# A change to a kernel

A Trainium2 kernel in raw Bass. Each change is traced through the code before it is run; then its result is given, and at the end why.

## The inputs

From the reference program:

~~~python
D_MODEL = 2048
BATCH = 1
SEQ = 256
DEPTH = 1
DEC_BATCH = 8
DEC_SEQ = 16
PAST_LEN = 128
CHUNK = 64
Q_BLOCK = 128
SPARSE_Q_BLOCK = CHUNK
MLA_HEADS = D_MODEL // 256
MLA_NOPE = 128
MLA_ROPE = 64
MLA_V = 128
KV_LORA = 512
DSA_HEADS = D_MODEL // 256
DSA_HEAD_DIM = 128
IDX_HEADS = 16
IDX_DIM = 64
TOPK_MAX = 256
N_BUCKETS = 32
MAX_DISTANCE = 128
ROPE_THETA = 10000.0
EPS = 1e-6
WIDTH_A = MLA_HEADS * MLA_V
WIDTH_B = DSA_HEADS * DSA_HEAD_DIM
MIX_WIDTH = WIDTH_A + WIDTH_B
IN_SPLITS = (MLA_HEADS * (MLA_NOPE + MLA_ROPE), KV_LORA, MLA_ROPE, WIDTH_A,
             WIDTH_B, WIDTH_B, WIDTH_B, IDX_HEADS * IDX_DIM, IDX_DIM, IDX_HEADS, WIDTH_B)
IN_WIDTH = sum(IN_SPLITS)
kernel_name = "hybrid_mla_dsa_streaming_step"
_drawn_inputs = setup_inputs
def setup_inputs(seed: int = 0) -> dict:
    key = jax.random.key(seed)
    ks = jax.random.split(key, 24)
    nrm = lambda k, shape, s=1.0: jax.random.normal(k, shape, jnp.float32) * s
    return {
        "x_prompt": nrm(ks[0], (BATCH, SEQ, D_MODEL)),
        "x_sample": nrm(ks[1], (DEC_BATCH, DEC_SEQ, D_MODEL)),
        "cache_mla_ckv": nrm(ks[2], (DEPTH, DEC_BATCH, PAST_LEN, KV_LORA)),
        "cache_mla_krope": nrm(ks[3], (DEPTH, DEC_BATCH, PAST_LEN, MLA_ROPE)),
        "cache_dsa_k": nrm(ks[4], (DEPTH, DEC_BATCH, PAST_LEN, DSA_HEADS, DSA_HEAD_DIM)),
        "cache_dsa_v": nrm(ks[5], (DEPTH, DEC_BATCH, PAST_LEN, DSA_HEADS, DSA_HEAD_DIM)),
        "cache_idx_k": nrm(ks[6], (DEPTH, DEC_BATCH, PAST_LEN, IDX_DIM)),
        "c_prompt": nrm(ks[7], (BATCH, D_MODEL)),
        "c_sample": nrm(ks[8], (DEC_BATCH, D_MODEL)),
        "w_ada": nrm(ks[9], (DEPTH, D_MODEL, 3 * D_MODEL), 0.5 * D_MODEL ** -0.5),
        "b_ada": nrm(ks[10], (DEPTH, 3 * D_MODEL), 0.02),
        "ln_gain": 1.0 + nrm(ks[11], (DEPTH, D_MODEL), 0.02),
        "w_in": nrm(ks[12], (DEPTH, D_MODEL, IN_WIDTH), D_MODEL ** -0.5),
        "mla_kv_gain": 1.0 + nrm(ks[13], (DEPTH, KV_LORA), 0.02),
        "w_uk": nrm(ks[14], (DEPTH, MLA_HEADS, MLA_NOPE, KV_LORA), KV_LORA ** -0.5),
        "w_uv": nrm(ks[15], (DEPTH, MLA_HEADS, MLA_V, KV_LORA), KV_LORA ** -0.5),
        "rel_bias": nrm(ks[16], (N_BUCKETS, DSA_HEADS), 0.5),
        "out_gain_a": 1.0 + nrm(ks[17], (DEPTH, WIDTH_A), 0.02),
        "out_gain_b": 1.0 + nrm(ks[18], (DEPTH, WIDTH_B), 0.02),
        "w_out": nrm(ks[19], (DEPTH, MIX_WIDTH, D_MODEL), MIX_WIDTH ** -0.5),
        "final_gain": 1.0 + nrm(ks[20], (D_MODEL,), 0.02),
    }
def setup_inputs(seed=0):
    import zlib
    import numpy as np
    out = dict(_drawn_inputs(seed))
    spreads = {}
    factors = {'mla_kv_gain': 7.98,
     'out_gain_a': 156.158,
     'out_gain_b': 162.162,
     'final_gain': 23.331,
     'cache_mla_ckv': 8.0,
     'cache_mla_krope': 8.0}
    for name, (base, spread) in spreads.items():
        noise = np.random.default_rng([zlib.crc32(name.encode()), seed]).standard_normal(out[name].shape)
        drawn = base * np.exp(spread * noise) if base else spread * noise
        out[name] = __import__('jax').numpy.asarray(drawn.astype(out[name].dtype))
    for name, factor in factors.items():
        out[name] = (out[name] * factor).astype(out[name].dtype)
    return out
~~~

## The kernel

This version passes the check below. Parts that the changes do not touch are left out, as marked.

~~~python
from contextlib import ExitStack
import numpy as np
import concourse.bass as bass
from concourse import mybir
F32 = mybir.dt.float32
F32R = mybir.dt.float32r
ALU = mybir.AluOpType
ACT = mybir.ActivationFunctionType
AX = mybir.AxisListType
P = 128
D = 2048
KT = D // P
NT = 3
TOK = NT * P
SEQ, DB, DS, PAST = 256, 8, 16, 128
HEADS, HD, ROPE, LORA = 8, 128, 64, 512
CB = LORA // P
# ... lines 18 to 49 left out
    for kind in ("qi", "qb", "gb"):
# ... lines 51 to 54 left out
CHUNKS = chunks()
# ... lines 56 to 61 left out
    kind, j, per = CHUNKS[c][:3]
    column = PIECES[j][0] if kind == "gp" else j
    if kind in ("ga", "gp") and column < 3 and k < 1:
        return range(int(4 * k), int(4 * k) + 2)
    return range(per * k, per * (k + 1))
CHUNK_OF = {ch[:2]: c for c, ch in enumerate(CHUNKS)}
# ... lines 68 to 94 left out
UNITS = units()
FIRST_UNIT = {ch[:2]: UNITS.index((c, unit_ks(ch)[0])) for c, ch in enumerate(CHUNKS)}
def rings():
    slots, before, counts, last = [], [], [0, 0], {}
    for u, (c, _) in enumerate(UNITS):
# ... lines 100 to 112 left out
        at = order.index(u)
# ... lines 114 to 127 left out
LAST_UNIT = {ch[:2]: UNITS.index((c, unit_ks(ch)[-1])) for c, ch in enumerate(CHUNKS)}
# ... lines 129 to 144 left out
    out, before, ring = [], [], 0
    for kind, j, _, nb in CHUNKS:
        if kind in ADA:
# ... lines 148 to 150 left out
        elif (kind, j) in (("ga", 0), ("ga", 2)):
# ... lines 152 to 156 left out
        elif kind in ("qi", "qb", "gb"):
# ... lines 158 to 162 left out
        before.append([sum(x.count(b) for x in out) for b in mine])
        out.append(mine)
    return out, before
# ... lines 166 to 172 stand in the diff
ROUNDS = [(1, 3 * n, 3) for n in range(2)] + [(1, 6, 2)]
ROUNDS += [(0, 3 * n, 3) for n in range(2)] + [(0, 6, 2)] + [(2, 0, 3), (2, 3, 2)]
def plan():
    rows = [[] for _ in UNITS]
    def put(u, *steps):
        rows[u] += steps
    def run(u, kind, n, stride=1):
        for i in range(n):
            rows[u + stride * i].append((kind, i))
    put(0, ("xsq", 0), ("xsq", 1), ("xsq", 2), ("xr", 0), ("xs", 0), ("xs", 1), ("xs", 2))
    u = LAST_UNIT["gp", 1]
# ... lines 184 to 207 left out
    run(u + 2, "kiT", NT)
    run(u + 1, "rq", NT)
    run(u + 2, "qrT", 2)
    put(u + 4, ("qrsT", 0))
    u += 5
    for h in range(HEADS + 1):
        if h < HEADS:
            put(max(u + h - 4, LAST_UNIT["m1", 0] + 5), ("ld_ukT", h))
            put(u + h, ("uks", h))
        if h:
# ... lines 218 to 234 stand in the diff
    put(u, ("krc", 0))
    u += HEADS // 2
    put(u - 1, ("ld_ckT", 0), ("ld_ck", 0), ("ld_ckT", 1), ("ld_ck", 1), ("ld_ck", 2))
    put(u + 1, ("st", 0))
    u += 2
    for n in range(DB + 3):
        if n == 1 or 3 <= n < DB + 2:
            put(u + n, ("sp", max(n - 2, 0)))
        if n >= 3:
            put(u + n, ("so", n - 3))
# ... lines 245 to 299 left out
        for kind, lag in (("dsoT", 3), ("dsp", 1), ("dso", 2), ("ds", 0), ("ks", -1)):
# ... lines 301 to 313 left out
        for kind, lag in (("dp", 0), ("dt", 1), ("dv", 2)):
# ... lines 315 to 337 left out
        for kind, i in row:
# ... lines 339 to 345 left out
USES = uses()
# ... lines 347 to 349 left out
def packed_units(w_ada, w_in, w_out):
# ... lines 351 to 354 left out
    for u, (c, k) in enumerate(UNITS):
        kind, j = CHUNKS[c][:2]
# ... lines 357 to 375 left out
        elif kind in ("m0", "m1"):
            for h in range(4):
                c0 = QA0 + 192 * (h + 4 * (kind == "m1")) + P
                dst[:, :, ROPE * h:ROPE * (h + 1)] = w_in[:, ks, c0:c0 + ROPE]
            c0 = KR0 if kind == "m0" else KI0
            dst[:, :, 256:n] = w_in[:, ks, c0:c0 + n - 256]
        elif kind == "qn":
            for h in range(2):
                c0 = QA0 + 192 * (2 * j + h)
# ... lines 385 to 412 left out
def program(nc, i, o, ctx):
# ... lines 414 to 445 left out
    def at(name, kib, shape, dt=F32):
        off = u0 + int(kib * 1024)
        assert off + 4 * int(np.prod(shape[1:])) <= 229344, name
        return nc.alloc_sbuf_tensor_at(name, shape, dt, offset=off)
    wuvT = at("wuvT", 0, [P, CB, HEADS * HD])
# ... lines 451 to 469 left out
    qnT = at("qnT", 16, [P, HEADS, TOK])
    qrT = at("qrT", 28, [P, 4, SEQ])
    qrsT = at("qrsT", 33, [P, DB, HEADS, DS])
    ckv_hi, ckvT = at("ckv_hi", 37, [P, CB, SEQ], F32R), at("ckvT", 41, [P, CB, P])
    ckv_lo = at("ckv_lo", 70, [P, CB, SEQ], F32R)
    wuv_hi = [at(f"wuv_hi{q}", kib, [P, HEADS * HD], F32R) for q, kib in enumerate((82, 86, 90, 62))]
    wuv_lo = at("wuv_lo", 0, [P, CB, HEADS * HD], F32R)
    wuk_hi = [at(f"wuk_hi{n}", kib, [P, CB, HD], F32R) for n, kib in enumerate((74, 95.5))]
    wuk_lo = at("wuk_lo", 66, [P, 2, CB, HD], F32R)
    krT = [at("krT0", 43, [P, TOK]), at("krT1", 94, [P, TOK])]
    kiT = at("kiT", 44.5, [P, TOK])
    knT = at("knT", 46, [P, HEADS, SEQ])
    vm = at("vm", 54, [P, 2, HEADS * HD])
    wuk = at("wuk", 62, [P, 2, LORA])
# ... lines 484 to 489 stand in the diff
    qlT = at("qlT", 46, [P, CB, DB, P])
    ckvc = at("ckvc", 16, [P, 4, LORA])
    cnew, cnew_r = at("cnew", 24, [P, 2, LORA]), at("cnew_r", 94, [P, LORA], F32R)
    pnew_r = at("pnew_r", 96, [P, 2, P], F32R)
    ckvcT = at("ckvcT", 62, [P, 3, CB, NKEY])
# ... lines 495 to 536 left out
    bank = {n: nc.alloc_psum_tensor(f"bank{n}", [P, 512], F32) for n in "STO"}
# ... lines 538 to 545 left out
    def sem(name):
        if name not in sems:
            sems[name] = ctx.enter_context(nc.semaphore(name))
        return sems[name]
    raw_loaded = [sem(f"raw_loaded{n}") if n < RAW or n % 2 == 0 else None for n in range(RAW + ARAW)]
    hi_ready, lo_ready, unit_used = sem("hi_ready"), sem("lo_ready"), sem("unit_used")
    proj_free = [sem(f"proj_free{n}") for n in range(NPB + 3)]
    full = {b: sem(f"bank_{b}_full") for b in "STO"}
    free = {b: sem(f"bank_{b}_free") for b in "STO"}
# ... lines 555 to 583 left out
    def filled(eng, kind, n, b=None):
        b = b or STEP_BANKS[kind][-1]
        eng.wait_ge(full[b], USES[kind, n, b] + 1)
    def emptied(eng, kind, n, b=None):
        b = b or STEP_BANKS[kind][-1]
        eng.wait_ge(free[b], USES[kind, n, b] + 1)
    def moved(eng, kind, j):
        c = CHUNK_OF[kind, j]
        for b, before in zip(BANKS[c], BEFORE[c]):
            eng.wait_ge(proj_free[b], before + 1)
# ... lines 594 to 601 left out
    def _(sp):
        def x_load(t):
            sp.dma_start(x_sb[:, t, :], x_rows[0][:, t] if t < 2 else x_rows[1]).then_inc(sem(f"x_in{t}"), 16)
        x_load(0)
        sp.dma_start(c_cols[:], i["c_turned"]).then_inc(sem("c_in"), 16)
        sp.dma_start(eye_gains[:], i["eye_gains"]).then_inc(sem("eye_in"), 16)
        x_load(1)
        x_load(2)
        for u in LOADS:
# ... lines 611 to 613 left out
            if kind in ADA:
                second = UNITS.index((c, k + 1))
                if SLOT_BEFORE[second] is not None:
                    sp.wait_ge(unit_used, SLOT_BEFORE[second] + 1)
# ... lines 618 to 620 left out
            if SLOT_BEFORE[u] is not None:
                sp.wait_ge(unit_used, SLOT_BEFORE[u] + 1)
            w = width(u)
            sp.dma_start(raw_of(u)[:, 0:w], i["units"][PLAIN_OF[u], :, 0:w]).then_inc(raw_loaded[slot], 16)
        for t in range(NT - 1):
            for name, cols in (("y_lo", slice(0, D // 2)), ("y_hi", slice(D // 2, D))):
                sp.wait_ge(sem(name), t + 1)
                sp.dma_start(out_rows["y"][0][:, t, cols], res[:, t, cols]).then_inc(sem("y_out"), 16)
        for name, count, c0 in (("y_hi", NT, D // 2), ("y_lo", NT, 0), ("y_hi", NT + 1, 1536)):
            sp.wait_ge(sem(name), count)
            sp.dma_start(out_rows["y"][1][:, c0:c0 + 512], res[:, NT - 1, c0:c0 + 512]).then_inc(sem("y_out"), 16)
        sp.wait_ge(sem("y_out"), 16 * 2 * (NT + 1))
    @block.gpsimd
    def _(pool):
# ... lines 635 to 683 left out
            filled(pool, "xS", 5)
            load(kvg[:], bass.AP(i["mla_kv_gain"].tensor, 0, [[0, P], [1, LORA]]), "kvg_in")
        def ld_uvT(q):
# ... lines 687 to 693 stand in the diff
                filled(pool, "qrsT", 0)
            if h >= 2:
# ... lines 696 to 701 stand in the diff
        def ld_krc(_):
            filled(pool, "mp", HEADS - 1)
            load(krcT[0:ROPE, :, 0:P], i["krope_t"], "krcT_in")
        def ld_ckT(b):
            if b == 0:
                filled(pool, "qk", HEADS - 1)
            if b >= 3:
                filled(pool, "ss", b - 3)
# ... lines 710 to 778 left out
        def yh(n):
# ... lines 780 to 783 left out
            nc.gpsimd.tensor_tensor(hT_lo[:, n, :], src[:, n % 8, :], hT_hi[:, n, :].bitcast(F32),
                                    ALU.subtract).then_inc(sem("hT_ready"), 1)
        def st_gate(j):
            moved(pool, "gate", j)
            for g in range(4):
                c0 = 1024 * j + 256 * g
                pool.dma_start(gate_d[:, c0:c0 + 256], modA[32 * g:32 * g + 9, j, :]).then_inc(gate_out, 16)
# ... lines 791 to 804 left out
        for u, (c, k) in enumerate(UNITS):
            kind, j = CHUNKS[c][:2]
            if last_unit(u) and (kind, j) in staged_count:
                moved(pool, kind, j)
                if kind in ("kb", "vb"):
                    cols = slice(512 * j, 512 * (j + 1))
# ... lines 811 to 824 left out
    def _(act):
# ... lines 826 to 831 left out
        def copy(out, in_, scale=1.0, func=ACT.Copy, **kw):
            return nc.scalar.activation(out, in_, func, scale=scale, **kw)
# ... lines 834 to 846 left out
        def evict(c, u):
# ... lines 848 to 859 left out
            for n, b in enumerate(BANKS[c]):
# ... lines 861 to 871 left out
                elif kind in ("m0", "m1"):
                    h0, c0, w = (0, 0, 64) if kind == "m0" else (4, 64, 80)
# ... lines 874 to 902 left out
        def xS(n):
            t, g = (2 * n + 1) % NT, (2 * n + 1) // NT
            filled(act, "xS", n)
            copy(xsT[:, 4 * g:4 * g + 4, P * t:P * (t + 1)],
                 bank["S"][:].rearrange("p (k q) -> p k q", q=P)).then_inc(free["S"], 1)
# ... lines 908 to 945 left out
                copy(ckvT[:], turned).then_inc(free["T"], 1)
        def uks(h_):
# ... lines 948 to 954 stand in the diff
                act.wait_ge(sem("ckvn_ready"), NT)
            if q == 2:
# ... lines 957 to 963 stand in the diff
                act.wait_ge(sem("krT_zero"), 1)
            for a in range(2):
                r = slice(ROPE * a, ROPE * (a + 1))
                copy(krT[a][r, P * t:P * (t + 1)], bank["S"][r, 0:P])
            copy(kiT[:, P * t:P * (t + 1)], bank["S"][:, P:2 * P]).then_inc(free["S"], 1)
        def qrT_(t):
            filled(act, "qrT", t, "T")
            copy(qrT[:, :, P * t:P * (t + 1)], bank["T"][:].rearrange("p (k q) -> p k q", q=P),
                 scale=MLA_SCALE).then_inc(free["T"], 1)
        def qrsT_(n):
            for g, b in enumerate("TO"):
                filled(act, "qrsT", n, b)
                for hh in range(4):
                    ins = copy(qrsT[0:ROPE, :, 4 * g + hh, :],
# ... lines 978 to 986 stand in the diff
                                           ACT.Exp, bias=stat[:, 32 + 2 * e + s0:33 + 2 * e + s0],
                                           accum_out=stat[:, 36 + 2 * e + s0:37 + 2 * e + s0])
# ... lines 989 to 992 left out
        def mp(h_):
            prompt_exp(h_, "mp")
        def dp(h_):
            prompt_exp(h_, "dp")
        def prompt_T(kind, h_):
# ... lines 998 to 1004 stand in the diff
            act.wait_ge(sem(kind + "_max"), b + 1)
            e = b % 2
            expo(e, [(0, NKEY, 0)], bank["S"][:, 0:NKEY]).then_inc(free["S"], 1)
        def ss(b):
            sample_exp("ss", b)
        def ds(b):
            act.wait_ge(sem("ds_max"), b + 1)
            expo(b % 2, [(0, NKEY, 0)]).then_inc(sem("ds_exp"), 1)
# ... lines 1013 to 1019 stand in the diff
                filled(act, "so", b - 1)
            copy(cnew_r[:], cnew[:, b % 2, :]).then_inc(sem("cnew_rounded"), 1)
        def dsp(b):
            filled(act, "dsp", b, "T")
            copy(probsT[:, b % 2, 0:P], bank["T"][:, P:2 * P])
# ... lines 1025 to 1045 left out
        def ysq(g):
# ... lines 1047 to 1059 left out
        def ip(n):
# ... lines 1061 to 1065 left out
        def is_(n):
# ... lines 1067 to 1070 left out
            for a, name in enumerate("ST"):
                filled(act, "is", n, name)
                nc.scalar.activation(rls[:, n % 4, a, :], bank[name][:, 0:NKEY], ACT.Relu).then_inc(free[name], 1)
        def kl(t):
            filled(act, "kl", t, "T")
            copy(kT[:, 0:4, P * t:P * (t + 1)],
# ... lines 1077 to 1083 stand in the diff
        def y_lo(t):
            act.wait_ge(sem("frstd"), t + 1)
            step = 512 if t == NT - 1 else D // 2
            for c0 in range(0, D // 2, step):
                part = res[:, t, c0:c0 + step]
                copy(part, part, scale=stat[:, 48 + t:49 + t]).then_inc(sem("y_lo"), 1)
# ... lines 1090 to 1134 left out
    def _(dve):
# ... lines 1136 to 1141 left out
        V = nc.vector
        def split(u):
# ... lines 1144 to 1150 left out
            V.tensor_tensor(w_lo[:, SLOT[u], 0:w], raw_of(u)[:, 0:w], high(u)[:, 0:w].bitcast(F32),
                            ALU.subtract).then_inc(lo_ready, 1)
# ... lines 1153 to 1173 left out
        def modT_(n):
            filled(dve, "modT", n)
            w, k0 = (2, 2 * n) if n < 2 else (MQ, MQ * (n - 1))
            part = modT[:, :, k0:k0 + w, :]
# ... lines 1178 to 1180 left out
                ins = V.tensor_tensor(part[:, a], bank["O"][:, 32 * w * a:32 * w * (a + 1)].rearrange("p (k j) -> p k j", j=32)[:, :, 0:9],
                                      b_cols[:, a].unsqueeze(2).broadcast_to([P, w, 9]), ALU.add)
# ... lines 1183 to 1187 left out
        def h(m):
# ... lines 1189 to 1191 left out
            if m == 0:
                for kt in range(2):
# ... lines 1194 to 1197 left out
                    cols = slice(512 * kt, 512 * (kt + 1))
                    V.tensor_tensor(w_lo[:, SLOT[FIRST], cols], raw_of(FIRST)[:, cols], high(FIRST)[:, cols].bitcast(F32),
                                    ALU.subtract).then_inc(lo_ready, 1)
                    dve.wait_ge(chain, links[0])
                    dve.wait_ge(sem("hT_hi_ready"), kt + 1)
                    V.tensor_tensor(hT_lo[:, kt, 0:SEQ], h_first[:, kt, :], hT_hi[:, kt, 0:SEQ].bitcast(F32),
                                    ALU.subtract).then_inc(sem("hT_ready"), 1)
            smp = xsT[:, 2 * m:2 * m + 2, SEQ:TOK].rearrange("p k (b t) -> p k b t", t=DS)
            for a, op in ((1, ALU.mult), (0, ALU.add)):
                cols = modT[:, a, 2 * m:2 * m + 2, 1:9].unsqueeze(3).broadcast_to([P, 2, DB, DS])
# ... lines 1208 to 1211 left out
        def hl(m):
            pair = slice(2 * m, 2 * m + 2)
            dve.wait_ge(sem("hT_hi_ready"), 2 * m + 2 + MORE)
            cols = slice(0 if m else SEQ, TOK)
            V.tensor_tensor(hT_lo[:, pair, cols], xsT[:, pair, cols], hT_hi[:, pair, cols].bitcast(F32),
                            ALU.subtract).then_inc(sem("hT_ready"), 2 if m else 1)
# ... lines 1218 to 1226 left out
        def ckT(t):
            if t < 2:
                dve.wait_ge(sem("ckv_hi_ready"), t + 1)
                rows = slice(P * t, P * (t + 1))
# ... lines 1231 to 1243 stand in the diff
                t = [a.rearrange("p (t h e) -> p t h e", t=src.shape[1], e=32) for a in t]
            else:
                t = [a.rearrange("p (h e) -> p h e", e=32) for a in t]
            lo_, hi_ = (Ellipsis, slice(0, 32)), (Ellipsis, slice(32, 64))
# ... lines 1248 to 1251 left out
            V.tensor_tensor(out[..., 0:32], t[0], t[1], ALU.subtract)
            return V.tensor_tensor(out[..., 32:64], t[2], t[3], ALU.add)
        def rk(_):
# ... lines 1255 to 1259 left out
            V.memset(krT[1][0:ROPE, :], 0.0)
            V.memset(qrsT[ROPE:P].rearrange("p b h t -> p (b h t)"), 0.0).then_inc(sem("krT_zero"), 1)
            link(rotate(krd[:, :, 0, :], misc[:, :, 0:ROPE], cossin[:, 0], cossin[:, 1], NT * 32))
# ... lines 1263 to 1268 left out
            rotate(qro[:, t], qrr[:, t], bc[0], bc[1], HEADS * 32).then_inc(sem("rq_ready"), 1)
            dve.wait_ge(sem("rq_ready"), t + 1)
# ... lines 1271 to 1276 stand in the diff
            for p0, w, s0 in ((0, P, 0), (P, 2 * P, 1)):
                ins = V.tensor_tensor_reduce(probs[:, e, p0:p0 + w], bank["S"][:, p0:p0 + w], mask(p0, w), 1.0,
                                             -BIG, ALU.add, ALU.max, stat[:, 40 + 2 * e + s0:41 + 2 * e + s0])
            ins.then_inc(free["S"], 1)
            dve.wait_ge(free["S"], USES[kind, h_, "S"] + 1)
# ... lines 1282 to 1291 left out
        def mp(h_):
# ... lines 1293 to 1299 left out
        def dp(h_):
# ... lines 1301 to 1308 left out
        def mv(h_):
            filled(dve, "mv", h_, "O")
            V.tensor_copy(o_aT[:, h_, 0:SEQ], bank["O"][:, 0:SEQ]).then_inc(free["O"], 1)
        def dv(h_):
            filled(dve, "dv", h_, "O")
            V.tensor_copy(o_bT[:, h_, 0:SEQ], bank["O"][:, 0:SEQ]).then_inc(free["O"], 1)
        def ql(h_, kind="ql", b="O"):
            filled(dve, kind, h_, b)
            V.tensor_copy(qlT[:, :, :, DS * h_:DS * (h_ + 1)],
                          bank[b][:].rearrange("p (k b t) -> p k b t", k=CB, t=DS)).then_inc(free[b], 1)
        def qk(h_):
            ql(h_, "qk", "T")
        def w1(_):
            split(SECOND)
        def krc_(_):
            V.memset(krcT[ROPE:P].rearrange("p b s -> p (b s)"), 0.0)
            V.memset(probs[:, :, 2 * P:3 * P], 0.0)
            V.tensor_copy(krcT[0:ROPE, :, P:NKEY],
                          krT[0][0:ROPE, SEQ:TOK].rearrange("p (b t) -> p b t", t=DS)).then_inc(sem("krc_new"), 1)
        def st(b):
# ... lines 1329 to 1334 left out
        def sample_max(kind, b):
            filled(dve, kind, b, "S")
            e = b % 2
            if kind == "ss":
                V.tensor_reduce(stat[:, 32 + 2 * e:33 + 2 * e], bank["S"][:, 0:NKEY], AX.X, ALU.max,
                                negate=True).then_inc(sem("ss_max"), 1)
                dve.wait_ge(free["S"], USES["ss", b, "S"] + 1)
            else:
                V.tensor_tensor_reduce(probs[:, e, 0:NKEY], bank["S"][:, 0:NKEY], comb[:, b, :], 1.0, -BIG, ALU.add,
                                       ALU.max, stat[:, 40 + 2 * e:41 + 2 * e]).then_inc(free["S"], 1)
                dve.wait_ge(free["S"], USES["ds", b, "S"] + 1)
# ... lines 1346 to 1350 left out
            if kind == "ss":
# ... lines 1352 to 1359 left out
        def ss(b):
            sample_max("ss", b)
# ... lines 1362 to 1368 stand in the diff
            dve.wait_ge(sem("cnew_rounded"), b + 1)
            V.tensor_tensor(cnew_r[64:P, :], cnew[64:P, b % 2, :], cnew_r[64:P, :].bitcast(F32),
                            ALU.subtract).then_inc(sem("cnew_split"), 1)
        def so(b):
            filled(dve, "so", b, "O")
            V.tensor_copy(qlT[:, :, b, :], bank["O"][:].rearrange("p (k q) -> p k q", k=CB)).then_inc(free["O"], 1)
        def oa(n):
            filled(dve, "oa", n, "O")
# ... lines 1377 to 1384 left out
        def ysq(g):
# ... lines 1386 to 1394 left out
        def yh(n):
# ... lines 1396 to 1399 left out
            V.tensor_tensor(hT_lo[:, n, :], o_bT[:, n % 8, :], hT_hi[:, n, :].bitcast(F32),
                            ALU.subtract).then_inc(sem("hT_ready"), 1)
# ... lines 1402 to 1409 left out
        def kic_(_):
            V.tensor_copy(kicT[:, :, P:NKEY],
                          kiT[:, SEQ:TOK].rearrange("p (b t) -> p b t", t=DS)).then_inc(sem("kic_new"), 1)
        def ip(n):
# ... lines 1414 to 1433 left out
                V.tensor_copy(idx[:, 2, 0:NKEY], bank["O"][:, 0:NKEY]).then_inc(free["O"], 1)
# ... lines 1435 to 1464 left out
        def dsoT(b):
            filled(dve, "dsoT", b)
            dst = o_bT[:, :, SEQ + DS * b:SEQ + DS * (b + 1)].rearrange("p (g m) t -> p m g t", m=2)
            for m in range(2):
                own = bank["S"][:, P * m:P * (m + 1)].rearrange("p (g q) -> p g q", q=32)[:, :, DS * m:DS * (m + 1)]
                ins = V.tensor_copy(dst[:, m], own)
            ins.then_inc(free["S"], 1)
        def dsn(n):
            emptied(dve, "dsoT", DB - 1)
            filled(dve, "dsn", n)
# ... lines 1475 to 1481 stand in the diff
        link(V.memset(stat[:], 0.0))
        V.memset(stat[:, 62:63], EPS).then_inc(sem("stat_set"), 1)
# ... lines 1484 to 1494 left out
        def last_tile(u, b):
            t = NT - 1
            for half in range(2):
                c0 = 1536 + 256 * half
# ... lines 1499 to 1516 left out
        for u, (c, k) in enumerate(UNITS):
# ... lines 1518 to 1541 left out
            if kind == "wo":
                cols = slice(512 * j, 512 * (j + 1))
# ... lines 1544 to 1573 left out
    def _(pe):
        mm, tr = nc.tensor.matmul, nc.tensor.transpose
        def take(kind, n, b):
            if USES[kind, n, b]:
                pe.wait_ge(free[b], USES[kind, n, b])
            return bank[b]
        def products(u):
# ... lines 1581 to 1605 left out
            if kind in WHOLE:
                pe.wait_ge(raw_loaded[SLOT[own_load(u)]], landed[own_load(u)])
                clear(0)
                for g in range(8 if kind == "ah" else 4):
# ... lines 1610 to 1614 left out
                    if kind == "ada":
                        cols = raw_of(u).rearrange("p (a n) -> p a n", a=2)[:, :, P * g:P * (g + 1)]
                    else:
                        cols = raw_of(u)[:, 256 * g:256 * (g + 1)]
# ... lines 1619 to 1628 left out
            elif nb == NT:
                ncol = unit_cols(kind)
                for t in range(NT):
                    rows = slice(P * t, P * (t + 1))
# ... lines 1633 to 1640 left out
            else:
                for blk in range(2):
                    cols = slice(P * blk, P * (blk + 1))
# ... lines 1644 to 1669 left out
        def last_rows(t, k, part=slice(0, 512)):
# ... lines 1671 to 1673 left out
            c, rows = CHUNK_OF["wo", 3], slice(P * t, P * (t + 1))
# ... lines 1675 to 1689 left out
        def bias(n):
            pe.wait_ge(sem("small_in"), 32)
            mm(take("bias", n, "O")[0:HEADS, :], relb[0:32, :], onehot[0:32, :], start=True,
               stop=True).then_inc(full["O"], 1)
# ... lines 1694 to 1696 left out
        def turn(kind, n, b, i):
# ... lines 1698 to 1704 left out
            ins.then_inc(full[b], 1)
# ... lines 1706 to 1709 left out
        def modT_(n):
# ... lines 1711 to 1714 left out
            ins.then_inc(full["O"], 1)
        def ckT(t):
# ... lines 1717 to 1722 left out
            ins.then_inc(full["T"], 1)
        def kiT_(t):
# ... lines 1725 to 1727 left out
            tr(out[:, P:2 * P], kid[:, t].rearrange("p a e -> p (a e)"), eye[:]).then_inc(full["S"], 1)
        def qrT_(t):
            pe.wait_ge(sem("rq_ready"), t + 1)
            out = take("qrT", t, "T")
            for q in range(4):
                ins = tr(out[:, P * q:P * (q + 1)], qro[:, t, 2 * q:2 * q + 2, :].rearrange("p h e -> p (h e)"), eye[:])
            ins.then_inc(full["T"], 1)
        def qrsT_(n):
            pe.wait_ge(sem("rq_ready"), NT)
            for g, b in enumerate("TO"):
                out = take("qrsT", n, b)
                for hh in range(4):
# ... lines 1740 to 1746 stand in the diff
            out = take("kn", h_, "O")
            hi_, lo_ = wuk_hi[h_ % 2], wuk_lo[:, h_ % 2]
            for q in range(CB):
# ... lines 1750 to 1766 stand in the diff
            for q in range(3):
                ins = tr(out[:, P * q:P * (q + 1)], probs[:, h_ % 2, P * q:P * (q + 1)], eye[:])
            ins.then_inc(full["T"], 1)
        def prompt_values(kind, probs_kind, h_, v):
            pe.wait_ge(free["T"], USES[probs_kind, h_, "T"] + 1)
            out = take(kind, h_, "O")
            cols = slice(HD * h_, HD * (h_ + 1))
            mm(out[:, 0:SEQ], v[:, 0, cols], probsT[:, h_ % 2, 0:SEQ], start=True, stop=False)
            mm(out[:, P:SEQ], v[:, 1, cols], probsT[:, h_ % 2, SEQ:3 * P], start=False,
               stop=True).then_inc(full["O"], 1)
        def mp(h_):
# ... lines 1778 to 1794 stand in the diff
            for q in range(CB):
                ins = mm(out[:, P * q:P * (q + 1)], wuk[:, h_ % 2, P * q:P * (q + 1)], qnT[:, h_, SEQ:TOK], start=True,
                         stop=True)
            ins.then_inc(full[b], 1)
        def qk(h_):
            ql(h_, "qk", "T")
        def ss(b):
            pe.wait_ge(sem(f"ckvcT_in{b % 3}"), 16 * (b // 3 + 1))
            pe.wait_ge(sem("st_new"), b + 1)
            if b == 0:
                pe.wait_ge(sem("krc_new"), 1)
                pe.wait_ge(sem("krcT_in"), 16)
                pe.wait_ge(free["O"], USES["ql", HEADS - 2, "O"] + 1)
                pe.wait_ge(free["T"], USES["qk", HEADS - 1, "T"] + 1)
# ... lines 1809 to 1811 left out
            mm(out[:, 0:NKEY], qrsT[:, b].rearrange("p h t -> p (h t)"), krcT[:, b, :], start=False,
               stop=True).then_inc(full["S"], 1)
        def sp(b):
# ... lines 1815 to 1817 left out
            tr(out[:, 2 * P:3 * P], probs[:, b % 2, 2 * P:3 * P], eye[:]).then_inc(full["T"], 1)
        def so(b):
            pe.wait_ge(free["T"], USES["sp", b, "T"] + 1)
# ... lines 1821 to 1823 left out
            for q in range(CB):
                cols = slice(P * q, P * (q + 1))
                mm(out[:, cols], ckvc[:, b % 4, cols], probsT[:, b % 2, 0:P], start=True, stop=False)
                ins = mm(out[:, cols], cnew_r[:, cols], pnew_r[:, b % 2, :], start=False, stop=True)
            ins.then_inc(full["O"], 1)
        def oa(n):
            if n == 0:
                pe.wait_ge(sem("wuvT_in"), 2 * 16 * CB)
# ... lines 1832 to 1837 left out
            ins.then_inc(full["O"], 1)
        def ysq(g):
            pe.wait_ge(sem("sq_summed"), 7 * (g + 1))
            mm(take("ysq", g, "O")[:, 0:TOK], ones[:], ysums[g][:], start=True, stop=True).then_inc(full["O"], 1)
        def ip(n):
# ... lines 1843 to 1846 left out
            for q in range(per):
                for a, b in enumerate("ST"):
# ... lines 1849 to 1851 left out
                    if q == per - 1:
                        ins.then_inc(full[b], 1)
        def is_(n):
# ... lines 1855 to 1860 left out
            for a, name in enumerate("ST"):
                r = slice(IE * a, IE * (a + 1))
                mm(outs[a][:, 0:NKEY], q_isT[r, b].rearrange("p h t -> p (h t)"), kicT[r, b, :],
                   start=True, stop=True).then_inc(full[name], 1)
        def iacc(g):
# ... lines 1866 to 1868 left out
            for name in "ST":
                pe.wait_ge(free[name], USES["is", 4 * g + 3, name] + 1)
            for a in range(2):
                for n in range(4):
                    rows = slice(2 * DS * n, 2 * DS * (n + 1))
                    ins = mm(bank["O"][rows, 0:NKEY], wsel[:, 2 * n + g, a, :], rls[:, n, a, :], start=g == a == 0,
                             stop=g == a == 1)
            ins.then_inc(full["O"] if g else sem("iacc_pe"), 1)
        def kl(t):
            pe.wait_ge(sem(f"kload_in{t % 2}"), 16 * (t // 2 + 1))
            for g, b in enumerate("TO"):
# ... lines 1880 to 1883 left out
                ins.then_inc(full[b], 1)
        def dp(h_):
            if h_ == 0:
                for j in range(4):
                    moved(pe, "qb", j)
                pe.wait_ge(free["T"], USES["kl", 2, "T"] + 1)
                pe.wait_ge(free["O"], USES["kl", 2, "O"] + 1)
# ... lines 1891 to 1893 left out
            ins.then_inc(full["S"], 1)
        def dt(h_):
            prompt_T("dt", "dp", h_)
        def dv(h_):
# ... lines 1898 to 1900 left out
        def ds(b):
# ... lines 1902 to 1911 left out
            ins.then_inc(full["S"], 1)
        def dsp(b):
# ... lines 1914 to 1916 left out
            tr(out[:, 2 * P:3 * P], znew[:, b, :], eye[:]).then_inc(full["T"], 1)
        def dso(b):
# ... lines 1919 to 1922 left out
            for m in range(2):
                for g in range(4):
                    r, cols = slice(32 * g, 32 * (g + 1)), slice(HD * (2 * g + m), HD * (2 * g + m + 1))
                    ins = mm(out[r, P * m:P * (m + 1)], probsT[:, b % 2, r], vc[:, cols], start=True, stop=True)
            ins.then_inc(full["O"], 1)
        def dsoT(b):
            emptied(pe, "dso", b)
            out = take("dsoT", b, "S")
            for m in range(2):
                ins = tr(out[:, P * m:P * (m + 1)], dsoS[:, P * m:P * (m + 1)], eye[:])
            ins.then_inc(full["S"], 1)
        def dsn(n):
            pe.wait_ge(sem("vs_in"), 16)
            emptied(pe, "dsp", DB - 1)
            out = take("dsn", n, "O")
            for q in range(4):
                h_ = 4 * n + q
                ins = mm(out[:, P * q:P * (q + 1)], vs[:, HD * h_:HD * (h_ + 1)], pnew[n][:, q, :], start=True,
# ... lines 1941 to 1947 stand in the diff
        pe.wait_ge(sem("cs_ready"), 1)
        pe.wait_ge(sem("ones_set"), 1)
# ... lines 1950 to 1981 left out
    arrays, ins, outs = {}, {}, {}
    for name in _INS:
        arrays[f"in_{name}"] = _np.ascontiguousarray(inputs[name])
        ins[name] = None
# ... lines 1986 to 1988 left out
        ins[name] = None
    for name in ins:
        a = arrays[f"in_{name}"]
        ins[name] = nc.dram_tensor(f"in_{name}", a.shape, mybir.dt.from_np(a.dtype), kind="ExternalInput").ap()
# ... lines 1993 to 1997 left out
~~~

## The check

Each version is built for the chip and then run in the instruction-level simulator with its race detector on. The run must end, and the outputs must be finite and agree with the reference within bounds. A version can fail by a data race, a semaphore race, a deadlock, NaN or inf, wrong values, a read of memory that it has not written, or a refusal by the build. The simulator fills memory that was never written with NaN and refuses most reads of bytes that still belong to an earlier tile.

## Change 1, to the kernel above

~~~diff
--- before.py
+++ after.py
@@ -166,7 +166,7 @@
 BANKS, BEFORE = banks()
 STEP_BANKS = {
     "bias": "O", "xT": "T", "xS": "S", "modT": "O", "ckT": "T", "kiT": "S", "qrT": "T", "qrsT": "TO",
-    "kn": "O", "vm": "O", "mp": "S", "mt": "T", "mv": "O", "ql": "O", "qk": "T", "ss": "S", "sp": "T", "so": "O", "oa": "O", "ysq": "O",
+    "kn": "O", "vm": "O", "vt": "T", "mp": "S", "mt": "T", "mv": "O", "ql": "O", "qk": "T", "ss": "S", "sp": "T", "so": "O", "oa": "O", "ysq": "O",
     "ip": "ST", "is": "ST", "iacc": "O", "kl": "TO", "dp": "S", "dt": "T", "dv": "O",
     "ds": "S", "dsp": "T", "dso": "O", "dsoT": "S", "dsn": "O",
 }
@@ -218,17 +218,19 @@
             put(u + h, ("kn", h - 1))
     for n, v in enumerate((LAST_UNIT["m1", 0] - 4, LAST_UNIT["m1", 0] - 2, LAST_UNIT["m1", 0], u + 4)):
         put(v, ("uvs", n))
-    run(u + HEADS + 1, "vm", 4)
-    u = max(u + HEADS + 5, LAST_UNIT["qn", 3] + 1)
+    for n in range(2):
+        put(u + HEADS + 1 + n, ("vm", n), ("vt", n))
+    u = max(u + HEADS + 4, LAST_UNIT["qn", 3] + 1)
+    put(u - 1, ("qs", 0), ("kns", 0))
     for h in range(HEADS + 2):
-        for kind, lag in (("mp", 0), ("mt", 1), ("mv", 2)):
-            if 0 <= h - lag < HEADS:
+        for kind, lag in (("kns", -1), ("mp", 0), ("mt", 1), ("mv", 2)):
+            if 0 <= h - lag < HEADS and (kind, h - lag) != ("kns", 0):
                 put(u + h, (kind, h - lag))
-    for n in range(CB):
-        put(u + 1 + n, ("ld_uvT", CB + n))
     put(u + HEADS, ("ld_krc", 0))
     for n in range(HEADS):
         put(u + HEADS + n // 2, ("ld_uk", n))
+    for n in range(CB):
+        put(u + HEADS + n, ("ld_uvT", CB + n))
     u += HEADS + 2
     for h in range(HEADS):
         put(u + h // 2, ("qk" if h % 2 else "ql", h))
@@ -484,6 +486,12 @@
     wukT = at("wukT", 66, [P, 2, CB, HD])
     probs = at("probs", 70, [P, 2, 3 * P])
     probsT = at("probsT", 73, [P, 2, 3 * P])
+    probsT_hi, probsT_lo = at("probsT_hi", 73, [P, 2, 3 * P], F32R), at("probsT_lo", 95.5, [P, 2, SEQ], F32R)
+    vm_hi, vm_lo = at("vm_hi", 54, [P, HEADS * HD], F32R), at("vm_lo", 66, [P, HEADS * HD], F32R)
+    qr_two = at("qr_two", 0, [P, HEADS, P], F32R)
+    kn_hi, kn_lo = at("kn_hi", 4, [P, 2, SEQ], F32R), at("kn_lo", 6, [P, 2, SEQ], F32R)
+    qn_hi, qn_lo = at("qn_hi", 8, [P, HEADS, P], F32R), at("qn_lo", 12, [P, HEADS, P], F32R)
+    kr_hi, kr_lo = at("kr_hi", 62, [P, SEQ], F32R), at("kr_lo", 63, [P, SEQ], F32R)
     stage = at("stage", 76, [P, NT, 512])
     o_aT = at("o_aT", 82, [P, HEADS, TOK])
     krcT = at("krcT", 28, [P, DB, NKEY])
@@ -687,7 +695,7 @@
             if q < CB:
                 pool.wait_ge(unit_used, LAST_UNIT["ada", 3] + 1)
             else:
-                filled(pool, "vm", 3)
+                filled(pool, "mp", HEADS - 1)
             load(wuvT[:, q % CB, :], i["w_uv_t"][:, q % CB, :], "wuvT_in")
         def ld_ukT(h):
             if h == 0:
@@ -696,6 +704,8 @@
                 filled(pool, "kn", h - 2)
             load(wukT[:, h % 2], i["w_uk_t"][h], f"wukT_in{h % 2}")
         def ld_uk(h):
+            if h == 0:
+                filled(pool, "mp", HEADS - 1)
             if h >= 2:
                 filled(pool, "qk" if h % 2 else "ql", h - 2)
             load(wuk[:, h % 2, :], i["w_uk"][0, h], f"wuk_in{h % 2}")
@@ -948,7 +958,7 @@
             act.wait_ge(sem(f"wukT_in{h_ % 2}"), 16 * (h_ // 2 + 1))
             if h_ >= 2:
                 filled(act, "kn", h_ - 2)
-            copy(wuk_hi[h_ % 2][:], wukT[:, h_ % 2]).then_inc(sem("wuk_hi_ready"), 1)
+            copy(wuk_hi[h_ % 2][:], wukT[:, h_ % 2]).then_inc(sem("key_hi_ready"), 1)
         def uvs(q):
             if q == 0:
                 act.wait_ge(sem("wuvT_in"), 16 * CB)
@@ -957,7 +967,7 @@
                 act.wait_ge(sem("bias_out"), 16)
             if q == 3:
                 filled(act, "qrsT", 0)
-            copy(wuv_hi[q][:], wuvT[:, q, :]).then_inc(sem("wuv_hi_ready"), 1)
+            copy(wuv_hi[q][:], wuvT[:, q, :]).then_inc(sem("up_hi_ready"), 1)
         def kiT_(t):
             filled(act, "kiT", t, "S")
             if t == 0:
@@ -978,9 +988,29 @@
                                bank[b][0:ROPE, P * hh:P * (hh + 1)].rearrange("p (b t) -> p b t", t=DS),
                                scale=MLA_SCALE)
                 ins.then_inc(free[b], 1)
-        def vm_(n):
-            filled(act, "vm", n, "O")
-            copy(vm[:, n // 2, 512 * (n % 2):512 * (n % 2 + 1)], bank["O"][:]).then_inc(free["O"], 1)
+        def vm_(n, kind="vm", g=0):
+            b = STEP_BANKS[kind]
+            filled(act, kind, n)
+            cols = slice(512 * g, 512 * (g + 1))
+            if n == 0:
+                copy(vm_hi[:, cols], bank[b][:]).then_inc(sem("up_hi_ready"), 1)
+            else:
+                copy(vm[:, 1, cols], bank[b][:]).then_inc(free[b], 1)
+        def vt_(n):
+            vm_(n, "vt", 1)
+        def qs(_):
+            filled(act, "vt", 1)
+            copy(qn_hi[:], qnT[:, :, P:SEQ])
+            for a in range(2):
+                r = slice(ROPE * a, ROPE * (a + 1))
+                copy(qr_two[r, a:HEADS:2, :], qrT[r, :, P:SEQ])
+                ins = copy(kr_hi[r, :], krT[a][r, 0:SEQ])
+            ins.then_inc(sem("up_hi_ready"), 1)
+        def kns(h_):
+            emptied(act, "kn", h_)
+            if h_ >= 2:
+                filled(act, "mp", h_ - 2)
+            copy(kn_hi[:, h_ % 2, :], knT[:, h_, :]).then_inc(sem("key_hi_ready"), 1)
         def expo(e, parts, src=None):
             for p0, w, s0 in parts:
                 ins = nc.scalar.activation(probs[:, e, p0:p0 + w], probs[:, e, p0:p0 + w] if src is None else src,
@@ -998,7 +1028,9 @@
             filled(act, kind, h_, "T")
             copy(probsT[:, h_ % 2, :], bank["T"][:, 0:3 * P]).then_inc(free["T"], 1)
         def mt(h_):
-            prompt_T("mt", h_)
+            filled(act, "mt", h_, "T")
+            copy(probsT[:, h_ % 2, SEQ:3 * P], bank["T"][:, SEQ:3 * P])
+            copy(probsT_hi[:, h_ % 2, 0:SEQ], bank["T"][:, 0:SEQ]).then_inc(sem("turned_hi"), 1)
         def dt(h_):
             prompt_T("dt", h_)
         def sample_exp(kind, b):
@@ -1013,7 +1045,7 @@
         def sp(b):
             filled(act, "sp", b, "T")
             copy(probsT[:, b % 2, 0:P], bank["T"][:, P:2 * P])
-            copy(pnew_r[:, b % 2, :], bank["T"][:, 2 * P:3 * P]).then_inc(sem("pnew_hi"), 1)
+            copy(pnew_r[:, b % 2, :], bank["T"][:, 2 * P:3 * P]).then_inc(sem("turned_hi"), 1)
         def cnx(b):
             act.wait_ge(sem(f"cnew_in{b % 2}"), 48 * (b // 2 + 1))
             if b:
@@ -1077,7 +1109,7 @@
                  bank["T"][:].rearrange("p (h s) -> p h s", s=P)).then_inc(free["T"], 1)
         steps = {"bias": bias, "xsq": xsq, "xr": xr, "xs": xs, "xS": xS, "w0": w0, "h": h, "ckn": ckn, "ckT": ckT, "uks": uks, "uvs": uvs,
                  "kiT": kiT_,
-                 "qrT": qrT_, "qrsT": qrsT_, "vm": vm_, "mp": mp, "mt": mt, "ss": ss, "sp": sp, "cnx": cnx,
+                 "qrT": qrT_, "qrsT": qrsT_, "vm": vm_, "vt": vt_, "qs": qs, "kns": kns, "mp": mp, "mt": mt, "ss": ss, "sp": sp, "cnx": cnx,
                  "osq": osq_, "ysq": ysq, "y": y, "yh": yh, "ip": ip, "is": is_, "kl": kl, "dp": dp,
                  "dt": dt,
                  "ds": ds, "dsp": dsp, "dso": dso}
@@ -1231,13 +1263,13 @@
                 V.tensor_tensor(ckv_lo[:, :, rows], bank["T"][:].rearrange("p (k q) -> p k q", q=P),
                                 ckv_hi[:, :, rows].bitcast(F32), ALU.subtract).then_inc(free["T"], 1)
         def uks(h_):
-            dve.wait_ge(sem("wuk_hi_ready"), h_ + 1)
+            dve.wait_ge(sem("key_hi_ready"), h_ + 1)
             V.tensor_tensor(wuk_lo[:, h_ % 2], wukT[:, h_ % 2], wuk_hi[h_ % 2][:].bitcast(F32),
-                            ALU.subtract).then_inc(sem("wuk_split"), 1)
+                            ALU.subtract).then_inc(sem("key_split"), 1)
         def uvs(q):
-            dve.wait_ge(sem("wuv_hi_ready"), q + 1)
+            dve.wait_ge(sem("up_hi_ready"), q + 1)
             V.tensor_tensor(wuv_lo[:, q, :], wuvT[:, q, :], wuv_hi[q][:].bitcast(F32),
-                            ALU.subtract).then_inc(sem("wuv_split"), 1)
+                            ALU.subtract).then_inc(sem("up_split"), 1)
         def rotate(out, src, cos, sin, w):
             t = [rt[:, n, 0:w] for n in range(4)]
             if len(src.shape) == 4:
@@ -1271,6 +1303,31 @@
         def kn(h_):
             filled(dve, "kn", h_, "O")
             V.tensor_copy(knT[:, h_, :], bank["O"][:, 0:SEQ]).then_inc(free["O"], 1)
+        def vm_(n, kind="vm", g=0):
+            if n:
+                return
+            b = STEP_BANKS[kind]
+            dve.wait_ge(sem("up_hi_ready"), CB + g + 1)
+            cols = slice(512 * g, 512 * (g + 1))
+            V.tensor_tensor(vm_lo[:, cols], bank[b][:], vm_hi[:, cols].bitcast(F32), ALU.subtract).then_inc(free[b], 1)
+        def vt_(n):
+            vm_(n, "vt", 1)
+        def qs(_):
+            dve.wait_ge(sem("up_hi_ready"), CB + 3)
+            V.tensor_tensor(qn_lo[:], qnT[:, :, P:SEQ], qn_hi[:].bitcast(F32), ALU.subtract)
+            for a in range(2):
+                r, other = slice(ROPE * a, ROPE * (a + 1)), slice(ROPE * (1 - a), ROPE * (2 - a))
+                V.tensor_tensor(qr_two[other, a:HEADS:2, :], qrT[r, :, P:SEQ], qr_two[r, a:HEADS:2, :].bitcast(F32), ALU.subtract)
+                ins = V.tensor_tensor(kr_lo[r, :], krT[a][r, 0:SEQ], kr_hi[r, :].bitcast(F32), ALU.subtract)
+            ins.then_inc(sem("up_split"), 1)
+        def kns(h_):
+            dve.wait_ge(sem("key_hi_ready"), HEADS + h_ + 1)
+            V.tensor_tensor(kn_lo[:, h_ % 2, :], knT[:, h_, :], kn_hi[:, h_ % 2, :].bitcast(F32),
+                            ALU.subtract).then_inc(sem("key_split"), 1)
+        def mt(h_):
+            dve.wait_ge(sem("turned_hi"), h_ + 1)
+            V.tensor_tensor(probsT_lo[:, h_ % 2, :], bank["T"][:, 0:SEQ], probsT_hi[:, h_ % 2, 0:SEQ].bitcast(F32),
+                            ALU.subtract).then_inc(free["T"], 1)
         def prompt_max(kind, h_, mask, between=None):
             filled(dve, kind, h_, "S")
             e = h_ % 2
@@ -1362,7 +1419,7 @@
         def ds(b):
             sample_max("ds", b)
         def sp(b):
-            dve.wait_ge(sem("pnew_hi"), b + 1)
+            dve.wait_ge(sem("turned_hi"), HEADS + b + 1)
             low = pnew_r[32:64, b % 2, :]
             V.tensor_tensor(low, bank["T"][32:64, 2 * P:3 * P], low.bitcast(F32), ALU.subtract).then_inc(free["T"], 1)
         def cnx(b):
@@ -1475,7 +1532,7 @@
             out = o_bT[:, 4 * n:4 * n + 4, SEQ:TOK]
             V.tensor_tensor(out, out, bank["O"][:].rearrange("p (h q) -> p h q", q=P), ALU.add).then_inc(free["O"], 1)
         steps = {"h": h, "hl": hl, "dsn": dsn, "xsq": xsq, "xr": xr, "xs": xs, "xT": xT, "modT": modT_, "ckn": ckn, "ckT": ckT, "uks": uks, "uvs": uvs, "rk": rk, "rq": rq,
-                 "kn": kn, "mp": mp, "dp": dp, "mv": mv, "dv": dv, "ql": ql, "qk": qk, "w1": w1, "krc": krc_, "st": st, "ss": ss, "ds": ds,
+                 "kn": kn, "vm": vm_, "vt": vt_, "qs": qs, "kns": kns, "mt": mt, "mp": mp, "dp": dp, "mv": mv, "dv": dv, "ql": ql, "qk": qk, "w1": w1, "krc": krc_, "st": st, "ss": ss, "ds": ds,
                  "sp": sp, "cnx": cnx, "so": so, "oa": oa, "osq": osq_, "ysq": ysq, "y": y, "yh": yh, "wsel": wsel_, "kic": kic_, "ip": ip,
                  "iacc": iacc,
                  "tk": tk, "comb": comb_, "kl": kl, "kz": kz, "ks": ks, "dsoT": dsoT}
@@ -1740,7 +1797,7 @@
                     ins = tr(out[0:ROPE, P * hh:P * (hh + 1)], qro[:, 2, 4 * g + hh, :], eye[:])
                 ins.then_inc(full[b], 1)
         def kn(h_):
-            pe.wait_ge(sem("wuk_split"), h_ + 1)
+            pe.wait_ge(sem("key_split"), h_ + 1)
             if h_ == 0:
                 pe.wait_ge(sem("ckv_out"), 32)
                 emptied(pe, "ckT", 1)
@@ -1750,17 +1807,19 @@
                 for m, (w, a) in enumerate(((hi_, ckv_hi), (hi_, ckv_lo), (lo_, ckv_hi))):
                     ins = mm(out[:, 0:SEQ], w[:, q, :], a[:, q, :], start=q == m == 0, stop=q == CB - 1 and m == 2)
             ins.then_inc(full["O"], 1)
-        def vm_(n):
-            out = take("vm", n, "O")
-            t, g = n // 2, n % 2
-            if n == 0:
-                pe.wait_ge(sem("wuv_split"), CB)
+        def vm_(t, kind="vm", g=0):
+            b = STEP_BANKS[kind]
+            out = take(kind, t, b)
+            if t == g == 0:
+                pe.wait_ge(sem("up_split"), CB)
             rows, cols = slice(P * t, P * (t + 1)), slice(512 * g, 512 * (g + 1))
             for q in range(CB):
                 hi_, lo_ = wuv_hi[q][:, cols], wuv_lo[:, q, cols]
                 for m, (a, w) in enumerate(((ckv_hi, hi_), (ckv_hi, lo_), (ckv_lo, hi_))):
                     ins = mm(out[:], a[:, q, rows], w, start=q == m == 0, stop=q == CB - 1 and m == 2)
-            ins.then_inc(full["O"], 1)
+            ins.then_inc(full[b], 1)
+        def vt_(t):
+            vm_(t, "vt", 1)
         def prompt_T(kind, scores, h_):
             pe.wait_ge(sem(scores + "_probs"), h_ + 1)
             out = take(kind, h_, "T")
@@ -1778,17 +1837,29 @@
             if h_ == 0:
                 for j in range(4):
                     moved(pe, "qn", j)
-                pe.wait_ge(free["O"], USES["vm", 3, "O"] + 1)
+                pe.wait_ge(sem("up_split"), CB + 1)
+            pe.wait_ge(sem("key_split"), HEADS + h_ + 1)
             out = take("mp", h_, "S")
-            for t, c0, w in ((0, 0, P), (1, P, 2 * P)):
-                rows = slice(P * t, P * (t + 1))
-                mm(out[:, c0:c0 + w], qnT[:, h_, rows], knT[:, h_, 0:w], start=True, stop=False)
-                ins = mm(out[:, c0:c0 + w], qrT[:, h_ // 2, rows], krT[h_ % 2][:, 0:w], start=False, stop=True)
-            ins.then_inc(full["S"], 1)
+            mm(out[:, 0:P], qnT[:, h_, 0:P], knT[:, h_, 0:P], start=True, stop=False)
+            mm(out[:, 0:P], qrT[:, h_ // 2, 0:P], krT[h_ % 2][:, 0:P], start=False, stop=True)
+            part = out[:, P:3 * P]
+            for n, (a, w) in enumerate(((qn_hi, kn_hi), (qn_hi, kn_lo), (qn_lo, kn_hi))):
+                mm(part, a[:, h_, :], w[:, h_ % 2, :], start=n == 0, stop=False)
+            mm(part, qr_two[:, h_, :], kr_hi[:], start=False, stop=False)
+            mm(part, qr_two[:, h_, :], kr_lo[:], start=False, stop=True).then_inc(full["S"], 1)
         def mt(h_):
             prompt_T("mt", "mp", h_)
         def mv(h_):
-            prompt_values("mv", "mt", h_, vm)
+            if h_ == 0:
+                emptied(pe, "vm", 1)
+                emptied(pe, "vt", 1)
+            pe.wait_ge(free["T"], USES["mt", h_, "T"] + 1)
+            out = take("mv", h_, "O")
+            cols = slice(HD * h_, HD * (h_ + 1))
+            for n, (v, a) in enumerate(((vm_hi, probsT_hi), (vm_hi, probsT_lo), (vm_lo, probsT_hi))):
+                mm(out[:, 0:SEQ], v[:, cols], a[:, h_ % 2, 0:SEQ], start=n == 0, stop=False)
+            mm(out[:, P:SEQ], vm[:, 1, cols], probsT[:, h_ % 2, SEQ:3 * P], start=False,
+               stop=True).then_inc(full["O"], 1)
         def ql(h_, kind="ql", b="O"):
             pe.wait_ge(sem(f"wuk_in{h_ % 2}"), 16 * (h_ // 2 + 1))
             out = take(kind, h_, b)
@@ -1941,7 +2012,7 @@
                          stop=True)
             ins.then_inc(full["O"], 1)
         steps = {"busy": busy, "bias": bias, "xT": xT, "xS": xS, "modT": modT_, "ckT": ckT, "kiT": kiT_, "qrT": qrT_,
-                 "qrsT": qrsT_, "kn": kn, "vm": vm_, "mp": mp, "mt": mt, "mv": mv, "ql": ql, "qk": qk, "ss": ss, "sp": sp, "so": so, "oa": oa, "ysq": ysq, "ip": ip, "is": is_,
+                 "qrsT": qrsT_, "kn": kn, "vm": vm_, "vt": vt_, "mp": mp, "mt": mt, "mv": mv, "ql": ql, "qk": qk, "ss": ss, "sp": sp, "so": so, "oa": oa, "ysq": ysq, "ip": ip, "is": is_,
                  "iacc": iacc, "kl": kl, "dp": dp, "dt": dt, "dv": dv, "ds": ds, "dsp": dsp, "dso": dso, "dsoT": dsoT,
                  "dsn": dsn}
         pe.wait_ge(sem("eye_in"), 16)
~~~

### Trace

1. Hunks in order. `STEP_BANKS` gains `"vt": "T"`. `plan()` replaces four `vm` rows by two rows of `vm`,`vt`, adds `qs` and `kns`, and moves `ld_uvT` 4..7 later. Twelve aliased F32R tiles appear. `ld_uvT` and `ld_uk` get waits on `mp` 7. `wuk_hi_ready`/`wuv_hi_ready`, their split partners and `pnew_hi` are renamed to the shared `key_hi_ready`, `up_hi_ready`, `key_split`, `up_split`, `turned_hi`. ACT and DVE get `vm`, `vt`, `qs`, `kns`, `mt` bodies. PE `vm`, `mp`, `mv` are rewritten. The dispatch tables are extended.

2. Can the shared counters mix? `up_hi_ready` comes only from ACT: uvs gives 1..4, `vm` 0 gives 5, `vt` 0 gives 6, `qs` gives 7. DVE waits `CB + g + 1` = 5 and 6, and `CB + 3` = 7. The last uvs is at row u+4, `vm` 0 at u+9, so the order holds. `up_split` comes only from DVE: 4 from uvs, then 5 from `qs`, because `vm`/`vt` increment `free[b]` instead; PE waits 4 and then `CB + 1` = 5. `key_hi_ready`: uks gives 1..8 (rows u..u+7), kns gives 9..16, and DVE waits `HEADS + h_ + 1`, which is 9, 12 and 16 for h_=0, 3, 7. `turned_hi`: mt gives 1..8, then sp waits `HEADS + b + 1`. All agree.

3. Do banks O and T get one release per use? `vm` 0: ACT copies the hi part and raises `up_hi_ready`, DVE subtracts and raises `free["O"]` once. `vm` 1: ACT raises `free["O"]` once, and DVE returns at `if n:`. PE takes `vm` 1 only after `free["O"]` counts `vm` 0, so the two engines' increments are ordered. `vt` does the same on T. In `mt`, ACT raises only `turned_hi` and DVE raises `free["T"]`. ACT and DVE read one bank in sequence, never together, which matters because the Trainium skill's PSUM page says reads against reads collide too.

4. Region 0–16 KiB, held by `wuv_lo`. `qr_two` is 8·128·4 = 4096 bytes, 0–4; `kn_hi` 4–6; `kn_lo` 6–8; `qn_hi` 8–12; `qn_lo` 12–16. The last reader of `wuv_lo` is `vt` 1. `qs` begins with `filled(act, "vt", 1)`, and `vm` 1 precedes it on PE, whose matmuls complete in program order. `kns` 0 follows `qs` on ACT. DVE writes follow `up_hi_ready` 7 or `key_hi_ready` 9. At the other end, `ld_uvT` 4..7 now waits `filled(pool, "mp", HEADS - 1)`, after the last read of all five.

5. Region 62–70. `kr_hi`/`kr_lo` (1 KiB each) sit on `wuv_hi[3]`, whose last reader is again `vt` 1. `ld_uk` 0 would overwrite them at 62, and its new wait on `mp` 7 stands in front of it; `ld_uk` 1 follows in Pool's program. `vm_lo`, 66–70, sits on `wuk_lo`: its write follows `vm` 0's fill, which follows kn 7 on PE. The next printed overlap is `ckvcT`, 62 to 68.75, loaded after `filled(pool, "qk", HEADS - 1)`, which follows mv 7.

6. Region 70–76 and 95.5–97.5. `probsT_hi` is `probsT` under another dtype. `probsT_lo` is 2·256·4 = 2 KiB on `wuk_hi[1]`, dead after kn 7. `cnew_r` (94–96) and `pnew_r` (96–97) come next. sp follows PE work after mv 7. `cnx` 0 waits only for `cnew_in0`, and the wait before that load is not printed; but slot 0 of `cnew` lies over `qnT`, 24–26, which qk 5 still reads, so a correct load already stands behind qk 5 and so behind mv 7. What other hidden tiles might lie at these offsets is left out.

7. Slot reuse in the head loop. `kns` h≥2 waits `filled(act, "mp", h_ - 2)`, freeing slot h%2 for `kn_hi`, and through the semaphore for `kn_lo`. For `mt` h, PE issues it in row u+h+1 while mv h−2 was in row u+h, so a fill of `mt` h means mv h−2 finished reading both halves.

8. Could the order deadlock? Row u+h has kns(h+1), mp(h), mt(h−1), mv(h−2). ACT kns(h+1) needs mp(h−1) from the previous PE row. PE mp(h) needs `key_split` 8+h+1 from the previous row's kns(h). DVE mt(h−1) waits for ACT mt(h−1), behind ACT mp(h), which needs DVE mp(h), already ahead in DVE's list. PE mv(h−2) waits for DVE mt(h−2), a row earlier. For h=0, `qs` and `kns` 0 are in row u−1, and for h=7, kns 8 is excluded by the range. No cycle. On Pool, `ld_uk` 2 waits ql 0, which needs only `wuk_in0`, already loaded.

9. Is the arithmetic right? For even heads (a=0) `qr_two` has hi in partitions 0–63 and lo in 64–127; for odd heads the reverse. `kr_hi[r]` takes `krT[a][r]`, so both halves hold the same rotary keys. `qr_two`·`kr_hi` plus `qr_two`·`kr_lo` is then the full product. The nope part drops only lo·lo. Each operand pair in a matmul is F32R with F32R, or F32 with F32. In mv, `vm_hi`/`vm_lo` carry keys 0–127 and `vm[:, 1]` the rest, matching blocks 0–1 and 2 of the transposed probabilities.

10. Accumulation flags: in mp, columns 0:128 finish before `start=n == 0` clears the bank's bits for `part`; data stay. In mv the start covers 0:256 and the final matmul adds to 128:256. Sound.

11. DVE `qs` operands: inputs `qrT[r]` and `qr_two[r, ...]` start in the same partition; only the output moves to `other`. For a=0 it writes heads 0,2,4,6 and for a=1 heads 1,3,5,7, so nothing it wrote is read back. No DVE read-after-write needs a wait there. `qn_hi`, `kr_hi` come from ACT through semaphore value 7.

12. Who writes what `qs` reads? `krT` columns 0–255 come from ACT kiT 0 and 1; PE took S for kiT 2 after their release, so `filled "vt", 1` carries that order. `qrT` releases T before `vt` takes it. `qnT` is written by the projection evictions of qn 0..3, and `qs` has no `moved(act, "qn", j)`; PE mp 0 has it. `qs` is at row u−1, at or after `LAST_UNIT["qn", 3]`. The qn branch of `evict`, the engine, and its place in the row are left out. If `evict` in ACT takes it before the row's steps, ACT's FIFO puts the write earlier. Whether `HEADS + 4` or `LAST_UNIT` wins the max cannot be formed either. This stays open, without a printed fault.

13. mv reads of the values: `emptied(pe, "vm", 1)` and `emptied(pe, "vt", 1)` cover `vm_hi`, `vm_lo` and `vm[:, 1]`, replacing the removed O wait in mp.

14. No certain fault was found. The riskiest new access is the read of `qnT` in `qs`, resting on rows `max(u + HEADS + 4, LAST_UNIT["qn", 3] + 1)` less one and on an unprinted eviction; a data race there is the likeliest failure. Among the overlays, the write over `wuv_lo` is closed by `filled(act, "vt", 1)`. The forecast is that the version passes.

Verdict before the run: it passes the check (chance of passing: 71 in 100).

### Result

The version failed with a data race.

~~~text
RaceCondition: Single-core race (core 0)
READ(qnT_91) without proper synchronization with prior op WRITE(qnT_91) which is Activation instruction #188, but this READ is only synchronized with Activation instructions through #186.
Prior Instruction I-1457 : ACT Activation wait:S[unit_used]>=128 out=[dt.float32@qnT_91_set+2304:[[3072, 128], [1, 384]]] in=[dt.float32@proj0_set:[[512, 128], [1, 384]], 0, 0.07216878364870322, 0] func=ActivationFunctionType.Copy  update:S[proj_free0]++1
Current Instruction I-1467 : ACT Activation wait:S[bank_T_full]>=14 out=[dt.float32r@qn_hi_121_set:[[1024, 128], [1, 1024]]] in=[dt.float32@qnT_91_set+128:[[3072, 128], [384, 8], [1, 128]], 0, 1, 0] func=ActivationFunctionType.Copy 
~~~

## Trying a fix

The message pairs two Activation instructions. Prior I-1457, #188, copies `proj0` into `qnT` at element 2304 = 6·384, head 6, and raises `proj_free0`; head 6 belongs to `qn` 3. Current I-1467 is `copy(qn_hi[:], qnT[:, :, P:SEQ])`: it starts at element 128 and spans eight heads. Its wait, `bank_T_full` >= 14, orders Activation only through #186. Step 12 saw that `qs` lacks `moved(act, "qn", j)`, but took queue order on ACT as enough; it does not show that the earlier write has landed. The change added this read; `mp` on PE has the waits, too late for it. A repair must wait for the evictions before the copy. In `qs` this also covers DVE, through `up_hi_ready` 7. `qrT`, `krT` and `knT` are covered by `vt` 1 and `emptied`.

~~~diff
--- before.py
+++ after.py
@@ -1001,4 +1001,6 @@
         def qs(_):
             filled(act, "vt", 1)
+            for j in range(4):
+                moved(act, "qn", j)
             copy(qn_hi[:], qnT[:, :, P:SEQ])
             for a in range(2):
~~~

Each `moved` waits for the bank releases that the `qn` evictions raise, so #188 has landed before `qn_hi` is copied, and DVE inherits that order. A deadlock would need an eviction placed after `qs`; the message shows head 6 in front of it, and the other left-out evictions likely stand there too. The counts are those PE already uses in `mp`. The remaining risk is a later overlay race or a wrong value that this stop hid. Chance of passing: 83 in 100.

The patched version passed the check.

The run confirms that the waits on `proj_free` close the reported pair and that no further fault stops the check; the patched version was not run on a chip. The patch cures the fault: `qs` now starts after the evictions have landed, and the whole change stays. The message names head 6 alone, so the waits for `qn` 0 to 2 were not shown to be needed.

## Why change 1 failed

The deciding rule comes from the message: program order on ACT does not count as synchronization between a write and a later read of the same bytes. Same-engine waits are often required, because the pipelines are deep. Before the change, `moved(pe, "qn", j)` in `mp` protected the PE reads.

Chip harm is unclear. The Trainium skill's VectorE page measured stale same-engine reads, and one ScalarE accumulator case, with no intervening op; this pair's gap on ACT is not run.

The trace in hindsight. Step 12 reached the exact place, then answered the missing wait with "ACT's FIFO puts the write earlier" and left the point open "without a printed fault". That takes issue order for completion order.

The printed code was enough to see that `qs` has no wait of its own for the evictions: `qs` is a new reader of `qnT` whose one wait concerns a different bank, and `mp` at `h_ == 0` shows a wait that would serve such a reader; that the wait on `vt` 1 does not carry the order either comes from the message. That the writer of head 6 is ACT comes from the message, because the `qn` branch of `evict` is left out.

On neither arm of `max(u + HEADS + 4, LAST_UNIT["qn", 3] + 1)` does `qs` itself wait for the eviction. The rows could matter to whether the wait on `vt` 1 carries the order through PE's earlier waits, and the message shows that it did not. Step 14 named this race the likeliest failure and still forecast a pass. The patched version leaves the rows alone and passes.

Step 5 also omitted `wukT`, which shares offset 66 with `wuk_lo`; PE's kn 7 fill follows its last reads too, so nothing changes. Step 8 says that `ql` 0 needs only `wuk_in0`; its `take` also waits for the previous release of bank O, but the patched run ended, so no deadlock comes of it. Step 1 miscounted the new F32R tiles: the diff adds eleven, not twelve.

To carry over. When a change adds a step that reads a buffer written earlier, look for a wait on the writer's own semaphore, or one that carries its order, even if writer and reader share an engine; FIFO order on ACT does not satisfy this checker.
